# A change to a kernel

A Trainium2 kernel in raw Bass for eight cores. Each change is traced through the code before it is run; then its result is given, and at the end why.

## The inputs

From the reference program:

~~~python
D_MODEL = 1024
BATCH = 1
SEQ = 1024
DEPTH = 2
CHUNK = 64
HEAD_DIM = 64
A_HEADS = 8
A_LEFT_CHUNKS = 8
A_MAX_REL = 256
B_Q_HEADS = 8
B_KV_HEADS = 2
B_GROUP = B_Q_HEADS // B_KV_HEADS
B_WINDOW = 128
B_LEFT_CHUNKS = B_WINDOW // CHUNK - 1
ROPE_THETA = 10000.0
RMS_EPS = 1e-6
WIDTH_A = A_HEADS * HEAD_DIM
WIDTH_B = B_Q_HEADS * HEAD_DIM
KV_WIDTH_B = B_KV_HEADS * HEAD_DIM
SPLITS = (WIDTH_A, WIDTH_A, WIDTH_A, WIDTH_A, WIDTH_B, KV_WIDTH_B, KV_WIDTH_B, WIDTH_B, D_MODEL, D_MODEL)
D_IN = sum(SPLITS)
kernel_name = "hybrid_chunked_relbias_swa_sink_gated_merge"
_drawn_inputs = setup_inputs
def setup_inputs(seed: int = 0) -> dict:
    key = jax.random.key(seed)
    ks = jax.random.split(key, 10)
    x = jax.random.normal(ks[0], (BATCH, SEQ, D_MODEL), jnp.float32)
    offsets = jax.random.randint(ks[1], (BATCH,), 0, 100000, dtype=jnp.int32)
    positions = offsets[:, None] + jnp.arange(SEQ, dtype=jnp.int32)[None, :]
    norm_g = 1.0 + 0.05 * jax.random.normal(ks[2], (DEPTH, D_MODEL), jnp.float32)
    w_in = jax.random.normal(ks[3], (DEPTH, D_MODEL, D_IN), jnp.float32) * D_MODEL ** -0.5
    rel_bias = 0.5 * jax.random.normal(ks[4], (DEPTH, A_HEADS, 2 * A_MAX_REL + 1), jnp.float32)
    sinks = 0.5 * jax.random.normal(ks[5], (DEPTH, B_Q_HEADS), jnp.float32)
    w_a_out = jax.random.normal(ks[6], (DEPTH, WIDTH_A, D_MODEL), jnp.float32) * WIDTH_A ** -0.5
    w_b_out = jax.random.normal(ks[7], (DEPTH, WIDTH_B, D_MODEL), jnp.float32) * WIDTH_B ** -0.5
    w_out = jax.random.normal(ks[8], (DEPTH, D_MODEL, D_MODEL), jnp.float32) * D_MODEL ** -0.5
    final_g = 1.0 + 0.05 * jax.random.normal(ks[9], (D_MODEL,), jnp.float32)
    return {"x": x, "positions": positions, "norm_g": norm_g, "w_in": w_in,
            "rel_bias": rel_bias, "sinks": sinks, "w_a_out": w_a_out,
            "w_b_out": w_b_out, "w_out": w_out, "final_g": final_g}
def setup_inputs(seed=0):
    import zlib
    import numpy as np
    out = dict(_drawn_inputs(seed))
    spreads = {}
    factors = {'norm_g': 6.359, 'sinks': 8.0}
    for name, (base, spread) in spreads.items():
        noise = np.random.default_rng([zlib.crc32(name.encode()), seed]).standard_normal(out[name].shape)
        drawn = base * np.exp(spread * noise) if base else spread * noise
        out[name] = __import__('jax').numpy.asarray(drawn.astype(out[name].dtype))
    for name, factor in factors.items():
        out[name] = (out[name] * factor).astype(out[name].dtype)
    return out
~~~

## The kernel

This version passes the check below. Parts that the changes do not touch are left out, as marked.

~~~python
from collections import namedtuple
from contextlib import ExitStack
import concourse.bass as bass
import numpy as np
from concourse import mybir
F32 = mybir.dt.float32
F32R = mybir.dt.float32r
I32 = mybir.dt.int32
ACT = mybir.ActivationFunctionType
ALU = mybir.AluOpType
CORES = 8
P = 128
DEPTH = 2
SEQ = 1024
D = 1024
CHUNK = 64
HD = 64
HEADS = 8
LEFT = {"A": 4, "B": 1}
A_MAX_REL = 256
WIDTH = HEADS * HD
KV_HEADS = 2
KVW = KV_HEADS * HD
HALF = HD // 2
# ... lines 25 to 29 left out
KC = D // P
ST = SEQ // P
HP = HEADS // 2
COL = dict(zip(("qA", "kA", "vA", "zA", "qB", "kB", "vB", "zB", "gA", "gB"),
               np.cumsum([0, WIDTH, WIDTH, WIDTH, WIDTH, WIDTH, KVW, KVW, WIDTH, D]).tolist()))
QT = ([3, 4, 5, 6, 7], [7])
KT = ([0, 1, 2, 3, 4, 5, 6, 7], [3, 4, 5, 6, 7])
KBT = ([2, 3, 4, 5, 6, 7], [6, 7])
NQ = [len(q) * P for q in QT]
NA = 3
NB = 5 * P
HT = ([3, 4, 5, 6, 7, 0, 1, 2], [3, 4, 5, 6, 7])
HT0 = (0, len(HT[0]))
ROOTS = [(0, [3], 1), (0, [4], 2), (0, [5], 3), (0, [6, 7], 5), (0, [0, 1, 2], 8),
         (1, [3, 4, 5], 26), (1, [6, 7], 28), (2, [7], 32)]
ROOT1 = 5
SW = (LEFT["A"] + 1) * P
TW = 2 * A_MAX_REL + 1
EXT = SW + P - 1
# ... lines 49 to 54 left out
    units = []
    for l in range(DEPTH):
        i = 0
        for which in "AB":
# ... lines 59 to 66 left out
OF_LAYER = [[t for t in UNITS if t.l == l] for l in range(DEPTH)]
END = [OF_LAYER[l][-1].g + 1 for l in range(DEPTH)]
FIRST_B = [[t for t in OF_LAYER[l] if t.which == "B"][0].i for l in range(DEPTH)]
# ... lines 70 to 74 left out
BLOCKS = [[("vA", 0), ("vA", 1), ("kA", 0), ("qA", 0), ("kA", 1), ("qA", 1), ("kA", 2), ("qA", 2), ("vA", 2), ("vA", 3),
# ... lines 76 to 82 left out
NW = len(BLOCKS[0])
W = {(l, *b): l * NW + i for l in range(DEPTH) for i, b in enumerate(BLOCKS[l])}
def block_id(n):
    kind, i = BLOCKS[n // NW][n % NW]
# ... lines 87 to 102 left out
PIECES, PN = [], {}
def add_piece(l, kind, a, b, blocks, tiles):
    PN[l, kind, a, b] = len(PIECES)
# ... lines 106 to 108 left out
    return [add_piece(l, "V", half, t, [("vA", 2 * half), ("vA", 2 * half + 1)], [t]) for t in tiles]
# ... lines 110 to 115 left out
def qb_pieces(l, half):
    tiles = ([3, 4], [5, 6], [7]) if l == 0 else ([7],)
    return [add_piece(l, "QB", half, i, [("qB", 2 * half), ("qB", 2 * half + 1)], ts) for i, ts in enumerate(tiles)]
# ... lines 119 to 132 left out
V_FIRST = [v_pieces(0, 0, HT[0]), None]
# ... lines 134 to 143 left out
V_FIRST[1] = [n for t in HT[1] for half in range(2) for n in v_pieces(1, half, [t])]
QA = [add_piece(1, "QA", half, 0, [("qA", 2 * half), ("qA", 2 * half + 1)], [7]) for half in range(2)]
# ... lines 146 to 160 left out
LAG_T, LAG_V, LAG_Y = 2, 3, 4
# ... lines 162 to 169 left out
for x in PIECES:
    if x.n in ENDS:
        latest[x.l] = OUT_AT[x.n] = max(latest[x.l], ENDS[x.n] + (x.kind in STAGED))
def rank(kinds):
    no, out = 0, {}
    for x in PIECES:
        if x.kind in kinds:
# ... lines 177 to 183 stand in the diff
    return [x.n for x in PIECES if x.l == l and x.kind in STAGED and ENDS.get(x.n) == s]
def out_at(l, s):
    return [x.n for x in PIECES if x.l == l and OUT_AT.get(x.n) == s]
FIRST_USE, LAST_PIECE = {}, {}
for x in PIECES:
# ... lines 189 to 222 left out
O_UNITS = ([(c, t) for c in range(4) for t in ([3, 4, 5], [6, 7])], [(c, [7]) for c in range(4)])
def last_unit(l, b):
    which, p = "AB"[b // HP], b % HP
# ... lines 226 to 231 left out
def build(nc, x, positions, norm_g, weights, rel_bias, sinks, final_g, rope_freq, pad, out):
    ctx = ExitStack()
    with ctx:
        base = (nc.sbuf_base + 1023) // 1024 * 1024 - 512
        def at(name, shape, dt, kb):
            return nc.alloc_sbuf_tensor_at(name, shape, dt, offset=base + int(kb * 1024))
        def sem(name):
            return ctx.enter_context(nc.semaphore(name))
        def wait(eng, s, value):
            if value > 0:
                eng.wait_ge(s, value)
# ... lines 243 to 249 left out
        xt = at("xt", [P, ST, D], F32, 156)
        xr = at("xr", [P, NB // P, D], F32, 136)
        xs7 = at("xs7", [P, D], F32, 108)
        junk = [at("junk0", [P, 2, D], F32, 128), at("junk1", [P, 2, 256], F32, 60), at("junk2", [P, 2, 256], F32, 102)]
        table = at("table", [DEPTH * HEADS, TW], F32, 136)
# ... lines 255 to 271 stand in the diff
        rc = [at("rc0", [P, 512], F32, 156), at("rc1", [P, 256], F32, 100)]
        rs = [at("rs0", [P, 512], F32, 158), at("rs1", [P, 256], F32, 186.5)]
        ya = at("ya", [P, HP, NB], F32, 178)
        yb = at("yb", [P, HP, NB], F32, 88)
        z_act = [at(f"z_act{i}", [P, NB], F32, 170 + 2.5 * i) for i in range(2)]
        yg = [[at("yg_hi", [P, KC, NB], F32R, 136), at("yg_lo", [P, KC, NB], F32R, 156)],
              None]
        mg = [[at("mg0_hi", [P, KC, NB], F32R, 40), at("mg0_lo", [P, KC, NB], F32R, 88)],
# ... lines 280 to 287 left out
        pad_bc = at("pad_bc", [P, SEQ], F32R, 196)
# ... lines 289 to 294 left out
        ones = at("ones", [P, P], F32R, 205.5)
# ... lines 296 to 309 left out
        acc = ctx.enter_context(nc.psum_tensor("acc", [P, 8, 512], F32))
        ext_dram = nc.dram_tensor("ext_dram", [DEPTH * HEADS, EXT + 1], F32, kind="Internal").ap()
# ... lines 312 to 314 left out
        x_in = [sem(f"x_in{m}") for m in range(ST)]
        x_res = [sem(f"x_res{m}") for m in range(ST)]
# ... lines 317 to 354 left out
        def used(n):
# ... lines 356 to 358 left out
            kind, b = BLOCKS[l][i]
# ... lines 360 to 374 left out
        def bank(n):
            return acc[:, 5 + n % 3, :]
        def turned(n):
            return bank(n).rearrange("p (b s) -> p b s", b=2)
        def rows_of(u):
            return slice(u * HD, u * HD + HD)
        def s_of(t):
            return s_buf[t.l][t.i % len(s_buf[t.l])]
        def s_pair(t):
            return s_of(t)[:, 0:528].rearrange("p (u c) -> p u c", u=2)
        def scores_psum(t):
            if t.which == "A":
                return flat(0)[:, P:P + len(t.keys) * P]
            return acc[:, t.i % 2, :].rearrange("p (u c) -> p u c", u=2)
        def head(t):
            return t.l * HEADS + 2 * t.p + t.u
        def tr_bank(g):
            return acc[:, 2 + g % 2, :]
        def y_place(t, u):
            cols = slice((t.m - QT[t.l][0]) * P, (t.m - QT[t.l][0] + 1) * P)
            if t.l == 1:
                return y1[rows_of(u), t.p + (HP if t.which == "B" else 0), :]
            return (ya if t.which == "A" else yb)[rows_of(u), t.p, cols]
# ... lines 398 to 405 left out
        def v_piece(t, m):
            return PN[t.l, "V", t.p // 2, m]
        def k_cols(x):
            if x.l == 1:
                return slice(320 * x.b, 320 * x.b + 320)
            return slice(0, NA * P) if x.b == 0 else slice(NA * P + 320 * (x.b - 1), NA * P + 320 * x.b)
        def k_moving(x):
            return [h[:, :, :] for h in hTa] if x.l == 0 and x.b == 0 else h_cols(x.b - (x.l == 0))
        def k_buffer(x):
            return k_st[x.l][x.a % 2 if x.l == 0 else x.a]
# ... lines 416 to 421 left out
        GA, BA, GB, BB = [acc[:, 2 * i:2 * i + 2, 0:320] for i in (0, 1, 3, 2)]
# ... lines 423 to 428 left out
        def last_of_pair(l, which, p):
            return [t for t in UNITS if (t.l, t.which, t.p) == (l, which, p)][-1]
        block = ctx.enter_context(nc.Block())
        @block.sync
        def _(sp):
            x_v = x.rearrange("(m p) c -> p m c", p=P)
            def load(n):
                if FORMER[n] is not None:
                    sp.wait_ge(*used(FORMER[n]))
                elif n >= OUT1:
                    sp.wait_ge(av_done, OF_LAYER[1][FIRST_B[1]].g)
# ... lines 440 to 442 left out
                elif n >= 18:
                    sp.wait_ge(av_done, OF_LAYER[0][FIRST_B[0]].g)
# ... lines 445 to 449 left out
            def load_bias(h):
                sp.wait_ge(bias_out[0 if h < BIAS_BUFS else 1 if h < HEADS else 2], 16)
                sp.dma_start(bias[h % BIAS_BUFS][:, :], bias_dram[h]).then_inc(bias_in[h % BIAS_BUFS], 16)
            def bias_rows(i, first, end):
                src = bass.AP(ext_dram.tensor, first * (EXT + 1) + P - 1, [[EXT + 1, end - first], [-1, P], [1, SW]])
                sp.dma_start(bias_dram[first:end], src).then_inc(bias_out[i], 16)
# ... lines 456 to 465 left out
            sp.dma_start(nsink, sinks.to_broadcast([P, DEPTH * HEADS])).then_inc(sinks_in, 16)
# ... lines 467 to 480 left out
            def steps(l):
                for s in range(STEP0[l], STEPS[l]):
# ... lines 483 to 488 left out
                    for h in range(l * HEADS + BIAS_BUFS, (l + 1) * HEADS):
                        former = last_of_head(h - BIAS_BUFS)
                        if former.i == s:
                            sp.wait_ge(mx_done, former.g + 1)
                            load_bias(h)
            steps(0)
            for n in range(LATE0, NW - 2):
                load(n)
                if n == LATE0 + 8:
                    sp.wait_ge(yg_l, 2 * HP)
# ... lines 499 to 508 left out
            sp.wait_ge(qk_done, END[1])
# ... lines 510 to 512 left out
            for half in range(2):
                sp.wait_ge(fin_y, half + 1)
# ... lines 515 to 518 left out
        def _(pool):
# ... lines 520 to 525 left out
            def split_hi(n):
                if hi_engine(n) == "pool":
                    raw, hi, _ = w_parts(n)
                    pool.wait_ge(*landed(n))
                    pool.tensor_scalar(hi, raw, 1.0, 1.0, ALU.mult, ALU.mult).then_inc(hi_pool, 1)
            def split_lo(n):
                if lo_engine(n) == "pool":
                    raw, hi, lo = w_parts(n)
                    pool.wait_ge(*hi_done(n))
                    pool.tensor_tensor(lo, raw, hi.bitcast(F32), ALU.subtract).then_inc(lo_pool, 1)
# ... lines 536 to 564 left out
            def sinks_of(t):
                former = t.g - len(s_buf[t.l])
                if t.i >= len(s_buf[t.l]):
                    pool.wait_ge(tr_done, GROUP0[former + 1])
# ... lines 569 to 590 left out
            def steps(l):
                units = OF_LAYER[l]
# ... lines 593 to 615 left out
        def _(pe):
            def mm3(dst, stat, mov, first, last):
                pe.matmul(dst, stat[0], mov[0], start=first, stop=False)
                pe.matmul(dst, stat[0], mov[1], start=False, stop=False)
                return pe.matmul(dst, stat[1], mov[0], start=False, stop=last)
            def h_transposes(l, i):
                pe.wait_ge(xs_done, HT0[l] + i + 1)
                if i >= 2:
                    pe.wait_ge(ht_lo, HT0[l] + i - 1)
                elif l == 1:
                    pe.wait_ge(x_new, 5 + i)
                t = HT[l][i]
                src = xs7[:, :] if l == 1 and t == QT[1][0] else x_tile(l, t)
# ... lines 629 to 642 stand in the diff
                    pe.wait_ge(g2_out, G2_NO[m])
            def piece(n, first, end):
                x = PIECES[n]
                if first == 0:
                    for w in x.blocks:
# ... lines 648 to 651 left out
                for c in range(first, end):
                    j, k = divmod(c, KC)
                    if x.tiles[0] is None:
                        mov = k_moving(x) if x.kind == "K" else h_cols(x.b)
                        mm = mm3(bank(n)[:, 0:mov[0].shape[2]], w_one(x.blocks[0], k), [v[:, k, :] for v in mov],
                                 k == 0, k == KC - 1)
                    elif whole(x.blocks[0]):
                        mm = pe.matmul(bank(n)[:, 0:256], h7[:, k, :], whole_pair(x.blocks[0], k), start=k == 0, stop=k == KC - 1)
                    else:
# ... lines 661 to 663 left out
                        mm = mm3(bank(n)[:, 256 * j:256 * j + 256], [v[:, k, :] for v in h_rows(t)],
                                 w_pair(x.blocks[0], k), k == 0, k == KC - 1)
                if end == KC * len(x.tiles):
                    mm.then_inc(pj_done, 1)
            def turn(n):
# ... lines 669 to 671 left out
                for cb in range(wide // P):
                    for j in range(len(x.tiles)):
                        mm = pe.transpose(turned(n)[:, cb, j * P:j * P + P],
                                          rc[x.l][:, j * wide + cb * P:j * wide + cb * P + P], ident[:, :])
                mm.then_inc(rt_ps, 1)
            def qk(t):
                if t.g == END[0]:
                    pe.wait_ge(ht_lo, HT0[1] + len(HT[1]))
                    pe.wait_ge(h7_set, 1)
                if t.i == 0 and t.l == 0:
                    pe.wait_ge(masks_set, MASK_STEPS)
# ... lines 683 to 697 stand in the diff
                        if a < own:
                            end = min(b, own)
                            pe.matmul(scores_psum(t)[:, a:end], ones[:, :], pad_bc[:, t.keys[0] * P + a:t.keys[0] * P + end],
                                      start=False, stop=False)
                        mm = pe.matmul(dst, q[:, 1, :], k[:, k0 + a:k0 + b], start=False, stop=True)
                    mm.then_inc(qk_done, 1)
                    return
# ... lines 705 to 715 stand in the diff
                                       start=part == 0, stop=part == 1)
                mm.then_inc(qk_done, 1)
            def tr(t):
                pe.wait_ge(pr_done, t.g + 1)
                for i, (first, k) in enumerate(parts_of(t)):
                    g = GROUP0[t.g] + i
                    wait(pe, pl_done, g - 1)
                    if t.which == "A":
                        for j in range(k):
                            a = (first + j) * P
                            mm = pe.transpose(tr_bank(g)[:, j * P:j * P + P], s_of(t)[:, a:a + P], ident[:, :])
                    else:
                        for j in range(2):
                            for u in range(2):
                                mm = pe.transpose(tr_bank(g)[:, (2 * j + u) * P:(2 * j + u + 1) * P],
                                                  s_pair(t)[:, u, j * P:j * P + P], ident[:, :])
# ... lines 732 to 737 stand in the diff
                    for j, m in enumerate(t.keys):
                        v = v_tile(t.l, t.p // 2, m)[:, t.p % 2, 2 * t.u:2 * t.u + 2, :].rearrange("p i c -> p (i c)")
                        mm = pe.matmul(acc[:, 4, 0:256], v, pt[t.g % 2][:, j, :, :], start=j == 0,
                                       stop=j == len(t.keys) - 1)
                else:
                    for u in range(2):
                        for j, m in enumerate(t.keys):
                            v = vb_st[t.l][:, m - KBT[t.l][0], t.p // 2, 1 - u:3 - u, :].rearrange("p i c -> p (i c)")
                            mm = pe.matmul(acc[:, 4, 256 * u:256 * u + 256], v, ptb[t.g % 2][:, j, :, u, :],
                                           start=j == 0, stop=j == 1)
                mm.then_inc(av_done, 1)
            def steps(l):
                units = OF_LAYER[l]
# ... lines 751 to 761 left out
            def gates_and_branches():
                pe.wait_ge(mx_done, END[0])
                pe.wait_ge(pl_done, GROUP0[END[0]])
                pe.wait_ge(pj_out, max(v for n, v in OUT_NO.items() if PIECES[n].l == 0))
                for i in range(KC):
                    for br, name in enumerate(("gA", "gB")):
                        n = W[0, name, i]
                        pe.wait_ge(*split_done(n))
                        wait(pe, sig_done, 2 * (i - 1) + br + 1)
                        for h in range(2):
                            mov = h_cols(h)
                            for k in range(KC):
                                mm = mm3((GA, GB)[br][:, h, :], w_one(n, k), [v[:, k, :] for v in mov], k == 0, k == KC - 1)
                        mm.then_inc(g_done, 1)
                    n = W[0, "ab", i]
                    pe.wait_ge(*split_done(n))
                    if i == 0:
                        pe.wait_ge(y_done, END[0])
                        pe.wait_ge(yg_l, 2 * HP)
                    for br in range(2):
                        wait(pe, mm_done, 3 * (i - 1) + br + 1)
                        for h in range(2):
                            for k in range(4):
                                mov = [v[:, 4 * br + k, 320 * h:320 * h + 320] for v in yg[0]]
                                mm = mm3((BA, BB)[br][:, h, :], w_one(n, 4 * br + k), mov, k == 0, k == 3)
                        mm.then_inc(yo_done, 1)
            def out_products():
                for f, (c, tiles) in enumerate(O_UNITS[0]):
# ... lines 790 to 796 left out
                    for j, t in enumerate(tiles):
                        rows = slice((t - NA) * P, (t - NA + 1) * P)
                        for k in range(KC):
                            if f == 0 and j == 0:
                                pe.wait_ge(mg_l, k + 1)
                            mm = mm3(o_psum(0, f)[:, 256 * j:256 * j + 256], [v[:, k, rows] for v in mg[0]], w_pair(n, k),
                                     k == 0, k == KC - 1)
                    mm.then_inc(o_done, 1)
# ... lines 805 to 818 left out
            for i in range(len(HT[1])):
                for half in range(2):
                    piece(V_FIRST[1][2 * i + half], 0, KC)
                if i + 2 < len(HT[1]):
                    h_transposes(1, i + 2)
# ... lines 824 to 830 stand in the diff
                if c >= 2:
                    pe.wait_ge(mg_h, KC + c - 1)
                for i in range(2):
                    mm = pe.transpose(merge_psum(c)[:, i * P:i * P + P], merged_row[:, 2 * c + i, :], ident[:, :])
                mm.then_inc(mt_ps, 1)
            def out_row(f, chunks):
# ... lines 837 to 842 left out
                for k in chunks:
                    pe.wait_ge(mg_h, KC + k // 2 + 1)
                    mm = pe.matmul(o_psum(1, f)[:, 0:256], mg[1][:, k, :], whole_pair(n, k), start=k == 0, stop=k == KC - 1)
                return mm
            for c, br in BRANCH_ORDER:
# ... lines 848 to 850 left out
                pe.wait_ge(zy_done, 2 * HP + 4 * br + 4)
                if c >= 2:
                    pe.wait_ge(mm_done, 3 * (KC + c - 2) + br + 1)
                for k in range(4):
                    mm = pe.matmul(branch_psum(c, br), y1[:, 4 * br + k, :], whole_pair(n, 4 * br + k), start=k == 0, stop=k == 3)
                mm.then_inc(yo_done, 1)
# ... lines 857 to 865 left out
        def _(act):
            copy = ACT.Copy
            n_squares = [0]
            def squares(l, t, c0, cols, part):
                wait(act, sq_done, n_squares[0] - 1)
# ... lines 871 to 873 left out
            def root(i):
                l, tiles, _ = ROOTS[i]
# ... lines 876 to 878 left out
            def split_hi(n):
                if hi_engine(n) == "act":
                    raw, hi, _ = w_parts(n)
                    act.wait_ge(*landed(n))
                    act.activation(hi, raw, copy).then_inc(hi_act, 1)
            def h_hi(l, i):
                t, no = HT[l][i], HT0[l] + i
                act.wait_ge(ht_ps, no + 1)
                act.activation(h_rows(t)[0], flat(i % 2).rearrange("p (k s) -> p k s", k=KC), copy).then_inc(ht_hi, 1)
            def evac_hi(n):
                x, ps = PIECES[n], bank(n)
                if x.kind in STAGED:
# ... lines 891 to 897 stand in the diff
                        act.wait_ge(av_done, last_of_pair(0, "A", 1).g + 1)
                    src = ps[:, 0:256].rearrange("p (j u c) -> p j u c", j=2, u=2)
                    ins = act.activation(v_tile(x.l, x.a, x.tiles[0])[:, :, 0:4:3, :], src, copy)
                elif x.kind == "K":
                    if x.l == 0 and x.a >= 2:
                        act.wait_ge(qk_done, last_of_pair(0, "A", x.a - 2).g + 1)
                    cols = k_cols(x)
                    for u in range(2):
                        ins = act.activation(k_buffer(x)[u][rows_of(u), cols], ps[rows_of(u), 0:cols.stop - cols.start], copy)
# ... lines 907 to 914 left out
                elif x.kind == "KV":
                    w = len(x.tiles) * P
                    cols = slice((x.tiles[0] - KBT[x.l][0]) * P, (x.tiles[0] - KBT[x.l][0]) * P + w)
                    for u in range(2):
                        src = ps[rows_of(u), 0:w]
                        act.activation(kb_st[x.l][rows_of(u), u, u, cols], src, copy)
                        ins = act.activation(kb_st[x.l][rows_of(1 - u), u, 1 - u, cols], src, copy)
                elif x.kind == "QB":
                    if x.l == 0:
                        act.wait_ge(qk_done, last_of_pair(0, "A", 2 + x.a).g + 1)
                    w = len(x.tiles) * P
# ... lines 926 to 936 stand in the diff
                        act.wait_ge(qk_done, OF_LAYER[0][FIRST_B[0]].g)
                    else:
                        act.wait_ge(zy_done, b - 1)
                    ins = act.activation(z_act[b % 2][:, 320 * half:320 * half + 320], ps[:, 0:320], ACT.Tanh, scale=0.5)
                ins.then_inc(pj_hi, 1)
            def z2_out_of(n):
                f = PIECES[n].a
                act.wait_ge(rt_ps, STAGE_NO[n])
                act.activation(z_row[:, 2 * f:2 * f + 2, :], turned(n)[:, :, 0:P], copy, scale=0.5).then_inc(z2_out, 1)
            def g2_out_of(n):
                x = PIECES[n]
                act.wait_ge(pj_done, n + 1)
                act.activation(gate_row[x.a][:, 2 * x.b:2 * x.b + 2, :],
                               bank(n)[:, 0:256].rearrange("p (k s) -> p k s", k=2), ACT.Tanh, scale=0.5).then_inc(g2_out, 1)
            def staged_hi(n):
                x = PIECES[n]
                if x.kind == "KV":
# ... lines 954 to 960 stand in the diff
                    act.activation(rc[1][:, :], bank(n)[:, 0:256], ACT.Tanh, scale=0.5).then_inc(z2_tanh, 1)
            def exps(t):
                i = t.g % 8
                act.wait_ge(mx_done, t.g + 1)
                if t.which == "A":
                    s = s_of(t)[:, 0:len(t.keys) * P]
                    act.activation(s, s, ACT.Exp, bias=nmax[:, i, 0:1], scale=-1.0,
                                   accum_out=esum[:, i, 0:1]).then_inc(ex_done, 1)
                    return
                for u in range(2):
                    s = s_pair(t)[:, u, 0:2 * P + 1]
# ... lines 972 to 977 stand in the diff
                    act.wait_ge(tr_done, g + 1)
                    if t.which == "A":
                        dst, src = pt[t.g % 2][:, first:first + k, 0, :], tr_bank(g)[:, 0:k * P].rearrange("p (n c) -> p n c", c=P)
                    else:
                        dst, src = ptb[t.g % 2][:, :, 0, :, :], tr_bank(g).rearrange("p (j u c) -> p j u c", j=2, u=2)
                    act.activation(dst, src, copy).then_inc(ph_done, 1)
            def y_out(t):
# ... lines 985 to 991 stand in the diff
                act.activation(yg[0][0][:, b, :], y_block(0, b), copy, scale=0.5).then_inc(yg_h, 1)
            def steps(l):
                units = OF_LAYER[l]
                for s in range(STEP0[l], STEPS[l]):
                    if 0 <= s < len(units):
                        exps(units[s])
                    for n in out_at(l, s):
                        {"Z2": z2_out_of, "G2": g2_out_of}.get(PIECES[n].kind, evac_hi)(n)
# ... lines 1000 to 1033 left out
            act.wait_ge(y_done, END[0])
            for b in range(2 * HP):
                gated_hi(b)
            for i in range(KC):
                for br in range(2):
                    act.wait_ge(g_done, 2 * i + br + 1)
                    wait(act, mm_done, 3 * (i - 1) + (1 if br == 0 else 3))
                    act.activation(halves(gate[br][:, :]), (GA, GB)[br], ACT.Tanh, scale=0.5).then_inc(sig_done, 1)
                act.wait_ge(mm_done, 3 * i + 3)
                act.activation(mg[0][0][:, i, :], merged[i % 2][:, :], copy, scale=0.5).then_inc(mg_h, 1)
# ... lines 1044 to 1073 left out
        def _(dve):
# ... lines 1075 to 1113 left out
            def inverse_root(i):
                l, tiles, sq = ROOTS[i]
# ... lines 1116 to 1130 left out
            def over_rms(l, i):
                t = HT[l][i]
                dst = xs7[:, :] if l == 1 and t == QT[1][0] else x_tile(l, t)
                dve.scalar_tensor_tensor(out=dst, in0=x_tile(l, t), scalar=rstd[:, l, t:t + 1], in1=norm_row[l][:, :],
                                         op0=ALU.mult, op1=ALU.mult).then_inc(xs_done, 1)
            def h_lo(l, i):
                hi, lo = h_rows(HT[l][i])
                dve.wait_ge(ht_hi, HT0[l] + i + 1)
                dve.tensor_tensor(lo, flat(i % 2).rearrange("p (k s) -> p k s", k=KC), hi.bitcast(F32),
                                  ALU.subtract).then_inc(ht_lo, 1)
            def split_lo(n):
                if lo_engine(n) == "dve":
                    raw, hi, lo = w_parts(n)
                    dve.wait_ge(*hi_done(n))
                    dve.tensor_tensor(lo, raw, hi.bitcast(F32), ALU.subtract).then_inc(lo_dve, 1)
            def evac_lo(n):
                x, ps = PIECES[n], bank(n)
                dve.wait_ge(pj_hi, OUT_NO[n])
                if x.kind == "V":
                    v = v_tile(x.l, x.a, x.tiles[0])
                    ins = dve.tensor_tensor(v[:, :, 1:3, :], ps[:, 0:256].rearrange("p (j u c) -> p j u c", j=2, u=2),
                                            v[:, :, 0:4:3, :].bitcast(F32), ALU.subtract)
                elif x.kind == "K":
                    cols = k_cols(x)
                    for u in range(2):
                        k = k_buffer(x)[u]
                        ins = dve.tensor_tensor(k[rows_of(1 - u), cols], ps[rows_of(u), 0:cols.stop - cols.start],
                                                k[rows_of(u), cols].bitcast(F32), ALU.subtract)
                elif x.kind == "Q":
                    cols = slice(320 * x.b, 320 * x.b + 320)
                    for u in range(2):
                        q, src = q_st[0][x.a % 2][u], ps[rows_of(u), 0:320]
                        hi = q[rows_of(u), 0, cols].bitcast(F32)
                        dve.tensor_tensor(q[rows_of(u), 1, cols], src, hi, ALU.subtract)
                        ins = dve.tensor_tensor(q[rows_of(1 - u), 0, cols], src, hi, ALU.subtract)
                elif x.kind == "KV":
                    w = len(x.tiles) * P
                    cols = slice((x.tiles[0] - KBT[x.l][0]) * P, (x.tiles[0] - KBT[x.l][0]) * P + w)
                    for u in range(2):
                        src, hi = ps[rows_of(u), 0:w], kb_st[x.l][rows_of(u), u, u, cols].bitcast(F32)
                        dve.tensor_tensor(kb_st[x.l][rows_of(u), u, 1 - u, cols], src, hi, ALU.subtract)
                        ins = dve.tensor_tensor(kb_st[x.l][rows_of(1 - u), u, u, cols], src, hi, ALU.subtract)
                elif x.kind == "QB":
                    w = len(x.tiles) * P
                    c0 = (x.tiles[0] - QT[x.l][0]) * P
                    for u in range(2):
# ... lines 1177 to 1188 stand in the diff
                ins.then_inc(pj_out, 1)
            def rope(n):
                x = PIECES[n]
                nt, wide, t0 = len(x.tiles), 4 if x.kind == "KV" else 8, x.tiles[0]
                ps = bank(n).rearrange("p (m g c) -> p m g c", m=2, c=HALF)[:, 0:nt, 0:wide, :]
                dve.wait_ge(pj_done, n + 1)
                wait(dve, rt_ps, STAGE_NO[n] - 1)
                both = [v[x.l][:, 0:nt * wide * HALF] for v in (rc, rs)]
                for dst, tb in zip(both, (cos_t, sin_t)):
                    dve.tensor_tensor(dst.rearrange("p (m g c) -> p m g c", m=nt, c=HALF), ps,
                                      tb[:, t0:t0 + nt, :].unsqueeze(2).to_broadcast([P, nt, wide, HALF]),
# ... lines 1200 to 1205 stand in the diff
                        dve.tensor_tensor(v[:, :, :, i, :], src, v[:, :, :, 1, :].bitcast(F32), ALU.subtract)
                dve.wait_ge(rope_m, 2 * ROPE_NO[n])
                c4, s4 = [v.rearrange("p (g t c) -> p g t c", t=2, c=HALF) for v in both]
                dve.tensor_tensor(c4[:, :, 0, :], c4[:, :, 0, :], s4[:, :, 1, :], ALU.subtract)
                dve.tensor_tensor(c4[:, :, 1, :], c4[:, :, 1, :], s4[:, :, 0, :], ALU.add).then_inc(rope_o, 1)
            def staged(n):
                x = PIECES[n]
                if x.kind in ("KV", "QB"):
# ... lines 1214 to 1222 left out
            def maxes(t):
                i = t.g % 8
                if t.i >= len(s_buf[t.l]):
                    dve.wait_ge(tr_done, GROUP0[t.g - len(s_buf[t.l]) + 1])
                dve.wait_ge(qk_done, t.g + 1)
                if t.which == "A":
                    w = len(t.keys) * P
                    dve.wait_ge(bias_set, head(t) + 1)
                    dve.tensor_tensor_reduce(s_of(t)[:, 0:w], scores_psum(t), bias[head(t) % BIAS_BUFS][:, SW - w:SW],
                                             -SCALE, 3e38, ALU.add, ALU.min, nmax[:, i, 0:1]).then_inc(mx_done, 1)
                    return
                dve.wait_ge(sk_done, sum(a.which == "B" for a in UNITS[:t.g + 1]))
                mi = t.m - NA
                for u in range(2):
                    s = s_pair(t)[:, u, :]
                    ins = dve.tensor_tensor_reduce(s[:, 0:2 * P].rearrange("p (n c) -> p n c", n=2),
                                                   scores_psum(t)[:, u, :].rearrange("p (n c) -> p n c", n=2),
                                                   mask_b[:, mi:6:5 - mi, :], -SCALE, s[:, 2 * P:2 * P + 1],
                                                   ALU.add, ALU.min, nmax[:, i, u:u + 1])
                ins.then_inc(mx_done, 1)
            def recips(t):
                i = t.g % 8
                heads = slice(0, 1 if t.which == "A" else 2)
# ... lines 1246 to 1253 stand in the diff
                        src = tr_bank(g)[:, 0:k * P].rearrange("p (n c) -> p n c", c=P)
                    else:
                        hi, lo = [ptb[t.g % 2][:, :, part, :, :] for part in range(2)]
                        src = tr_bank(g).rearrange("p (j u c) -> p j u c", j=2, u=2)
                    dve.tensor_tensor(lo, src, hi.bitcast(F32), ALU.subtract).then_inc(pl_done, 1)
            def y_add(t, part):
                if part == 0:
                    dve.wait_ge(y_half, t.g + 1)
                else:
                    dve.wait_ge(y_mid, t.g + 1)
                for u in [t.u] if t.which == "A" else range(2):
                    c0 = (0 if t.which == "A" else 256 * u) + P * part
                    y = y_place(t, u)
                    ins = dve.tensor_tensor(y, acc[rows_of(u), 4, c0:c0 + P], y, ALU.add)
                ins.then_inc((y_mid, y_done)[part], 1)
            def gating(l, b):
                which, p = "AB"[b // HP], b % HP
                if l == 0:
# ... lines 1272 to 1278 stand in the diff
                hi, lo = [v[:, b, :] for v in yg[0]]
                dve.wait_ge(yg_h, b + 1)
                dve.scalar_tensor_tensor(out=lo, in0=y_block(0, b), scalar=0.5, in1=hi.bitcast(F32),
                                         op0=ALU.mult, op1=ALU.subtract).then_inc(yg_l, 1)
            def steps(l):
# ... lines 1284 to 1292 stand in the diff
                        y_add(units[s - LAG_Y], 0)
                    if 0 <= s < len(units):
                        recips(units[s])
                    if l == 0 and old:
                        y_add(units[s - LAG_Y], 1)
                    for n in out_at(l, s):
                        if n in OUT_NO:
                            evac_lo(n)
# ... lines 1301 to 1306 left out
                    if l == 0 and 0 <= s < TAB_STEPS:
                        wait(dve, tab, s)
# ... lines 1309 to 1335 left out
            dve.wait_ge(zy_done, 2 * HP)
            for b in range(2 * HP):
                gated_lo(b)
            for i in range(KC):
                m = merged[i % 2][:, :]
                for br in range(2):
                    dve.wait_ge(sig_done, 2 * i + br + 1)
                    dve.wait_ge(yo_done, 2 * i + br + 1)
                    if br == 0:
                        wait(dve, mg_h, i - 1)
# ... lines 1346 to 1350 left out
                dve.scalar_tensor_tensor(out=mg[0][1][:, i, :], in0=m, scalar=0.5, in1=mg[0][0][:, i, :].bitcast(F32),
                                         op0=ALU.mult, op1=ALU.subtract).then_inc(mg_l, 1)
            def residual(f):
                c, tiles = O_UNITS[0][f]
# ... lines 1355 to 1370 left out
            h_lo(1, 0)
            inverse_root(ROOT1 + 1)
            over_rms(1, 3)
            h_lo(1, 1)
# ... lines 1375 to 1382 stand in the diff
                    dve.tensor_copy(h7[:, :, :], flat((i + 2) % 2).rearrange("p (k s) -> p k s", k=KC)).then_inc(h7_set, 1)
            steps(1)
            dve.wait_ge(g2_out, len(G2))
            for c in range(4):
                cols = slice(2 * c, 2 * c + 2)
# ... lines 1388 to 1436 left out
~~~

## The check

Each version is built for the chip and then run in the instruction-level simulator with its race detector on. The run must end, and the outputs must be finite and agree with the reference within bounds. A version can fail by a data race, a semaphore race, a deadlock, NaN or inf, wrong values, a read of memory that it has not written, or a refusal by the build. The simulator fills memory that was never written with NaN and refuses most reads of bytes that still belong to an earlier tile.

## Change 1, to the kernel above

~~~diff
--- before.py
+++ after.py
@@ -177,7 +177,8 @@
             no += 1
             out[x.n] = no
     return out
-OUT_NO = rank(("V", "K", "Q", "KV", "QB", "QA", "Z"))
+HI_NO = rank(("V", "K", "Q", "KV", "QB", "QA", "Z"))
+OUT_NO = {n: i for n, i in HI_NO.items() if PIECES[n].l == 0}
 STAGE_NO, ROPE_NO = rank(STAGED), rank(("KV", "QB"))
 KV_NO, G2_NO, Z2_NO = rank(("KV",)), rank(("G2",)), rank(("Z2",))
 def staged_at(l, s):
@@ -255,17 +256,19 @@
         ext = at("ext", [DEPTH * HEADS, EXT], F32, 141)
         norm_row = [at("norm_row0", [P, D], F32, 96), at("norm_row1", [P, D], F32, 182)]
         k_st = [[[at(f"k0{q}{u}", [P, SEQ], F32R, (128, 160)[q] + 4 * u) for u in range(2)] for q in range(2)],
-                [[at(f"k1{q}{u}", [P, NB], F32R, 40 + 5 * q + 2.5 * u) for u in range(2)] for q in range(HP)]]
+                [at(f"k1{q}", [P, NB], F32, 40 + 2.5 * q) for q in range(HP)]]
         q_st = [[[at(f"q0{q}{u}", [P, 2, NB], F32R, (136, 168)[q] + 5 * u) for u in range(2)] for q in range(2)]]
-        q1_st = at("q1_st", [P, HEADS, 2, P], F32R, 144)
-        v_st = [at("v_st0", [P, ST, 2, 4, HD], F32R, 80), at("v_st1", [P, NB // P, HP, 4, HD], F32R, 156)]
+        q1_st = at("q1_st", [P, HP, P], F32, 144)
+        v_st = [at("v_st0", [P, ST, 2, 4, HD], F32R, 80), at("v_st1", [P, NB // P, HEADS, HD], F32, 156)]
         v_late = at("v_late", [P, NA, 2, 4, HD], F32R, 96)
         qb_st = [[at(f"qb0{i}", [P, 4, NB], F32R, (136, 160)[i]) for i in range(2)],
-                 [at(f"qb1{i}", [P, 4, P], F32R, 60 + 2 * i) for i in range(2)]]
-        kb_st = [at("kb0", [P, KV_HEADS, 2, 6 * P], F32R, 40), at("kb1", [P, KV_HEADS, 2, 2 * P], F32R, 96)]
-        vb_st = [at("vb0", [P, 6, KV_HEADS, 3, HD], F32R, 52), at("vb1", [P, 2, KV_HEADS, 3, HD], F32R, 183.5)]
+                 [at(f"qb1{i}", [P, 2, P], F32, 60 + 2 * i) for i in range(2)]]
+        kb_st = [at("kb0", [P, KV_HEADS, 2, 6 * P], F32R, 40), at("kb1", [P, KV_HEADS, 2 * P], F32, 96)]
+        vb_st = [at("vb0", [P, 6, KV_HEADS, 3, HD], F32R, 52), at("vb1", [P, 2, KV_HEADS, HD], F32, 183.5)]
         pt = [at(f"pt{i}", [P, 5, 2, P], F32R, 102 + 5 * i) for i in range(2)]
         ptb = [at(f"ptb{i}", [P, 2, 2, 2, P], F32R, 102 + 5 * i) for i in range(2)]
+        pt1 = [at(f"pt1{i}", [P, 5, P], F32, 102 + 5 * i) for i in range(2)]
+        ptb1 = [at(f"ptb1{i}", [P, 2, 2, P], F32, 102 + 5 * i) for i in range(2)]
         s_buf = [[at(f"s0{i}", [P, SW], F32, 146 + 2.5 * i) for i in range(4)],
                  [at(f"s1{i}", [P, SW], F32, 176 + 2.5 * i) for i in range(3)]]
         bias = [at(f"bias{i}", [P, SW], F32, 188 + 2.5 * i) for i in range(BIAS_BUFS)]
@@ -629,14 +632,16 @@
                 for k in range(KC):
                     mm = pe.transpose(flat(i % 2)[:, k * P:k * P + P], src[:, k * P:k * P + P], ident[:, :])
                 mm.then_inc(ht_ps, 1)
+            def out_of_bank(n):
+                pe.wait_ge(*((pj_out, OUT_NO[n]) if n in OUT_NO else (pj_hi, HI_NO[n])))
             def bank_free(n):
                 x, m = PIECES[n], n - 3
                 if m < 0:
                     return
                 if PIECES[m].l != x.l:
                     pe.wait_ge(x_new, 7 if n % 3 == 0 else 8)
-                elif m in OUT_NO:
-                    pe.wait_ge(pj_out, OUT_NO[m])
+                elif m in HI_NO:
+                    out_of_bank(m)
                 elif m in Z2_NO:
                     pe.wait_ge(z2_out, Z2_NO[m])
                 else:
@@ -683,15 +688,21 @@
                     pe.wait_ge(ht_lo, len(HT[0]))
                 if t.which == "A":
                     if t.m == QT[t.l][0] and t.u == 0:
-                        pe.wait_ge(pj_out, OUT_NO[PN[0, "Q", t.p, 1]] if t.l == 0 else
-                                   max(OUT_NO[PN[1, "QA", t.p // 2, 0]], OUT_NO[PN[1, "K", t.p, 1]]))
+                        for n in [PN[0, "Q", t.p, 1]] if t.l == 0 else [PN[1, "QA", t.p // 2, 0], PN[1, "K", t.p, 1]]:
+                            out_of_bank(n)
                     wait(pe, mx_done, t.g)
-                    if t.l == 0:
-                        q = q_st[0][t.p % 2][t.u][:, :, (t.m - NA) * P:(t.m - NA + 1) * P]
-                        k = k_st[0][t.p % 2][t.u]
-                    else:
-                        q, k = q1_st[:, 2 * t.p + t.u], k_st[1][t.p][t.u]
                     own, k0 = (len(t.keys) - 1) * P, (t.keys[0] - KT[t.l][0]) * P
+                    if t.l == 1:
+                        q, k = q1_st[rows_of(t.u), t.p, :], k_st[1][t.p][rows_of(t.u), :]
+                        for a, b in ((0, 384), (384, own + P)):
+                            pe.matmul(scores_psum(t)[:, a:b], q, k[:, a:b], start=True, stop=False)
+                            end = min(b, own)
+                            mm = pe.matmul(scores_psum(t)[:, a:end], ones[:, :],
+                                           pad_bc[:, t.keys[0] * P + a:t.keys[0] * P + end], start=False, stop=True)
+                        mm.then_inc(qk_done, 1)
+                        return
+                    q = q_st[0][t.p % 2][t.u][:, :, (t.m - NA) * P:(t.m - NA + 1) * P]
+                    k = k_st[0][t.p % 2][t.u]
                     for a, b in ((0, 384), (384, own + P)):
                         dst = scores_psum(t)[:, a:b]
                         pe.matmul(dst, q[:, 0, :], k[:, k0 + a:k0 + b], start=True, stop=False)
@@ -705,11 +716,16 @@
                 if t.m == QT[t.l][0] and t.p % 2 == 0:
                     half = t.p // 2
                     last = PN[t.l, "QB", half, 2 if t.l == 0 else 0]
-                    pe.wait_ge(pj_out, max(OUT_NO[last], OUT_NO[PN[t.l, "KV", 0, 6]]))
+                    out_of_bank(last)
+                    out_of_bank(PN[t.l, "KV", 0, 6])
                 wait(pe, mx_done, t.g if t.i == FIRST_B[t.l] else t.g - 1)
                 kv, k0 = t.p // 2, (t.keys[0] - KBT[t.l][0]) * P
                 rows = slice((t.m - QT[t.l][0]) * P, (t.m - QT[t.l][0] + 1) * P)
                 for u in range(2):
+                    if t.l == 1:
+                        mm = pe.matmul(scores_psum(t)[:, u, :], qb_st[1][t.p // 2][rows_of(u), t.p % 2, :],
+                                       kb_st[1][rows_of(u), kv, :], start=True, stop=True)
+                        continue
                     q = qb_st[t.l][t.p // 2][:, 2 * (t.p % 2) + u, rows]
                     for part in range(2):
                         mm = pe.matmul(scores_psum(t)[:, u, :], q, kb_st[t.l][:, kv, part, k0:k0 + 2 * P],
@@ -732,6 +748,21 @@
                     mm.then_inc(tr_done, 1)
             def av(t):
                 pe.wait_ge(pl_done, GROUP0[t.g + 1])
+                if t.l == 1:
+                    pe.wait_ge(y_half, t.g)
+                    if t.which == "A":
+                        for m in t.keys:
+                            out_of_bank(v_piece(t, m))
+                    for u in [t.u] if t.which == "A" else range(2):
+                        for j, m in enumerate(t.keys):
+                            if t.which == "A":
+                                v, p = v_st[1][:, m - NA, 2 * t.p + u, :], pt1[t.g % 2][:, j, :]
+                            else:
+                                v, p = vb_st[1][:, m - KBT[1][0], t.p // 2, :], ptb1[t.g % 2][:, j, u, :]
+                            c0 = 0 if t.which == "A" else 256 * u
+                            mm = pe.matmul(acc[0:HD, 4, c0:c0 + P], v, p, start=j == 0, stop=j == len(t.keys) - 1)
+                    mm.then_inc(av_done, 1)
+                    return
                 wait(pe, y_done, t.g)
                 if t.which == "A":
                     pe.wait_ge(pj_out, max(OUT_NO[v_piece(t, m)] for m in t.keys))
@@ -824,7 +855,7 @@
             steps(1)
             pe.wait_ge(mx_done, END[1])
             pe.wait_ge(pl_done, GROUP0[END[1]])
-            pe.wait_ge(y_done, END[1])
+            pe.wait_ge(y_half, END[1])
             pe.wait_ge(g2_out, len(G2))
             def merge_transposes(c):
                 pe.wait_ge(mm_done, 3 * (KC + c) + 3)
@@ -891,7 +922,19 @@
                     act.wait_ge(rt_ps, STAGE_NO[n])
                 else:
                     act.wait_ge(pj_done, n + 1)
-                if x.kind == "V":
+                if x.l == 1 and x.kind == "V":
+                    dst = v_st[1][:, x.tiles[0] - NA, 4 * x.a:4 * x.a + 4, :]
+                    ins = act.activation(dst, ps[:, 0:256].rearrange("p (h c) -> p h c", c=HD), copy)
+                elif x.l == 1 and x.kind == "K":
+                    ins = act.activation(k_buffer(x)[:, k_cols(x)], ps[:, 0:320], copy)
+                elif x.l == 1 and x.kind == "KV":
+                    for u in range(2):
+                        for kv in range(KV_HEADS):
+                            ins = act.activation(kb_st[1][rows_of(u), kv, :], ps[rows_of(kv), 0:2 * P], copy)
+                elif x.l == 1 and x.kind in ("QB", "QA"):
+                    dst = qb_st[1][x.a][:, :, :] if x.kind == "QB" else q1_st[:, 2 * x.a:2 * x.a + 2, :]
+                    ins = act.activation(dst, turned(n)[:, :, 0:P], copy)
+                elif x.kind == "V":
                     if x.l == 0 and x.a == 1 and x.tiles[0] < NA:
                         act.wait_ge(tab_act, 2)
                     elif x.l == 0 and x.a == 1:
@@ -926,11 +969,6 @@
                     c0 = (x.tiles[0] - QT[x.l][0]) * P
                     for u in range(2):
                         ins = act.activation(qb_st[x.l][x.a][rows_of(u), u:4:2, c0:c0 + w], turned(n)[rows_of(u), :, 0:w], copy)
-                elif x.kind == "QA":
-                    for u in range(2):
-                        h, src = slice(4 * x.a + u, 4 * x.a + 4, 2), turned(n)[rows_of(u), :, 0:P]
-                        act.activation(q1_st[rows_of(u), h, 0, :], src, copy)
-                        ins = act.activation(q1_st[rows_of(1 - u), h, 1, :], src, copy)
                 else:
                     b, half = x.a, x.b
                     if b < 2:
@@ -954,7 +992,8 @@
                     act.wait_ge(rope_m, 2 * ROPE_NO[n])
                     t0 = x.tiles[0] - KBT[x.l][0]
                     src = bank(n).rearrange("p (m i c) -> p m i c", m=2, c=HD)[:, :, 2:4, :]
-                    act.activation(vb_st[x.l][:, t0:t0 + 2, :, 1, :], src, copy).then_inc(vb_hi, 1)
+                    v = vb_st[x.l][:, t0:t0 + 2]
+                    act.activation(v if x.l == 1 else v[:, :, :, 1, :], src, copy).then_inc(vb_hi, 1)
                 elif x.kind == "Z2":
                     act.wait_ge(pj_done, n + 1)
                     act.wait_ge(rt_ps, STAGE_NO[n] - 1)
@@ -972,6 +1011,8 @@
                     ins = act.activation(s, s, ACT.Exp, bias=nmax[:, i, u:u + 1], scale=-1.0, accum_out=esum[:, i, u:u + 1])
                 ins.then_inc(ex_done, 1)
             def p_hi(t):
+                if t.l == 1:
+                    return
                 wait(act, av_done, t.g - 1)
                 for i, (first, k) in enumerate(parts_of(t)):
                     g = GROUP0[t.g] + i
@@ -985,7 +1026,8 @@
                 act.wait_ge(av_done, t.g + 1)
                 for u in [t.u] if t.which == "A" else range(2):
                     c0 = 0 if t.which == "A" else 256 * u
-                    ins = act.activation(y_place(t, u), acc[rows_of(1 - u), 4, c0:c0 + P], copy)
+                    src = rows_of(1 - u) if t.l == 0 else slice(0, HD)
+                    ins = act.activation(y_place(t, u), acc[src, 4, c0:c0 + P], copy)
                 ins.then_inc(y_half, 1)
             def gated_hi(b):
                 act.wait_ge(zy_done, b + 1)
@@ -1177,12 +1219,6 @@
                         q = qb_st[x.l][x.a]
                         ins = dve.tensor_tensor(q[rows_of(1 - u), u:4:2, c0:c0 + w], turned(n)[rows_of(u), :, 0:w],
                                                 q[rows_of(u), u:4:2, c0:c0 + w].bitcast(F32), ALU.subtract)
-                elif x.kind == "QA":
-                    for u in range(2):
-                        h, src = slice(4 * x.a + u, 4 * x.a + 4, 2), turned(n)[rows_of(u), :, 0:P]
-                        hi = q1_st[rows_of(u), h, 0, :].bitcast(F32)
-                        dve.tensor_tensor(q1_st[rows_of(u), h, 1, :], src, hi, ALU.subtract)
-                        ins = dve.tensor_tensor(q1_st[rows_of(1 - u), h, 0, :], src, hi, ALU.subtract)
                 else:
                     z = z_act[x.a % 2][:, 320 * x.b:320 * x.b + 320]
                     ins = dve.scalar_tensor_tensor(out=z, in0=z, scalar=1.0, in1=ps[:, 0:320], op0=ALU.add, op1=ALU.mult)
@@ -1200,6 +1236,7 @@
                                       ALU.mult).then_inc(rope_m, 1)
                 if x.kind == "KV":
                     dve.wait_ge(vb_hi, KV_NO[n])
+                if x.kind == "KV" and x.l == 0:
                     v = vb_st[x.l][:, t0 - KBT[x.l][0]:t0 - KBT[x.l][0] + 2]
                     src = bank(n).rearrange("p (m i c) -> p m i c", m=2, c=HD)[:, :, 2:4, :]
                     for i in (0, 2):
@@ -1246,8 +1283,18 @@
                 dve.wait_ge(ex_done, t.g + 1)
                 dve.reciprocal(rinv[:, i, heads], esum[:, i, heads]).then_inc(ri_done, 1)
             def p_lo(t):
+                if t.l == 1:
+                    wait(dve, av_done, t.g - 1)
                 for i, (first, k) in enumerate(parts_of(t)):
                     g = GROUP0[t.g] + i
+                    if t.l == 1:
+                        dve.wait_ge(tr_done, g + 1)
+                        if t.which == "A":
+                            dst, src = pt1[t.g % 2][:, first:first + k, :], tr_bank(g)[:, 0:k * P].rearrange("p (n c) -> p n c", c=P)
+                        else:
+                            dst, src = ptb1[t.g % 2][:, :, :, :], tr_bank(g).rearrange("p (j u c) -> p j u c", j=2, u=2)
+                        dve.tensor_copy(dst, src).then_inc(pl_done, 1)
+                        continue
                     dve.wait_ge(ph_done, g + 1)
                     if t.which == "A":
                         hi, lo = [pt[t.g % 2][:, first:first + k, part, :] for part in range(2)]
@@ -1272,7 +1319,7 @@
                     dve.wait_ge(pj_out, OUT_NO[PN[0, "Z", b, 1]])
                 else:
                     dve.wait_ge(z2_out, b // 2 + 1)
-                dve.wait_ge(y_done, last_of_pair(l, which, p).g + 1)
+                dve.wait_ge(y_done if l == 0 else y_half, last_of_pair(l, which, p).g + 1)
                 y = y_block(l, b)
                 dve.tensor_tensor(y, y, z_act[b % 2][:, :] if l == 0 else z_row[:, b, :], ALU.mult).then_inc(zy_done, 1)
             def gated_lo(b):
@@ -1284,9 +1331,6 @@
                 units = OF_LAYER[l]
                 for s in range(STEP0[l], STEPS[l]):
                     old = 0 <= s - LAG_Y < len(units)
-                    if l == 1 and old:
-                        y_add(units[s - LAG_Y], 0)
-                        y_add(units[s - LAG_Y], 1)
                     if 0 <= s < len(units):
                         maxes(units[s])
                     if l == 0 and old:
@@ -1375,8 +1419,6 @@
             for i in range(len(HT[1])):
                 if i == 1:
                     over_rms(1, 4)
-                for half in range(2):
-                    evac_lo(V_FIRST[1][2 * i + half])
                 if i + 2 < len(HT[1]):
                     h_lo(1, i + 2)
                 if HT[1][min(i + 2, len(HT[1]) - 1)] == QT[1][0] and i + 2 < len(HT[1]):
~~~

### Trace

1. The hunks in order.
   - Ranks: `HI_NO` takes the old numbering, and `OUT_NO` keeps only layer 0.
   - Buffers: `k1`, `q1_st`, `v_st1`, `qb1`, `kb1`, `vb1` become plain F32 and smaller; `pt1` and `ptb1` are added at 102 and 107.
   - PE: `out_of_bank` waits on `pj_out` or `pj_hi`. `qk` for layer 1 uses 64-row operands into banks 0 and 1. `av` for layer 1 writes `acc[0:HD, 4, ...]` and waits on `y_half`. The tail wait becomes `y_half`.
   - ACT: new layer 1 evacuations for V, K, KV, QB, QA; a new vb shape; `p_hi` returns for layer 1; `y_out` reads partitions 0 to 63.
   - DVE: the QA low part is removed, the vb low part is limited to layer 0, `p_lo` copies for layer 1, gating waits on `y_half`, and `y_add` and the first V `evac_lo` calls go.

2. Semaphore numbering. Is `OUT_NO` still the count of `pj_out`? `rank` numbers in the order of `PIECES`, and filtering keeps the layer 0 numbers. The layer 1 `evac_lo` is skipped by `if n in OUT_NO`. `pj_hi` is incremented once per `evac_hi`, which matches `HI_NO`. `gates_and_branches` takes a maximum over layer 0 only. `ph_done` stops at its layer 0 count, and only layer 0 `p_lo` waits on it. The counts hold in the printed lines. A layer 1 `pj_out` wait in a left-out line cannot be seen.

3. K and Q of layer 1. `k_buffer(x)` gives `k_st[1][x.a]`, now one tensor [128, 640]. `k_cols` gives 0:320 and 320:640, so two pieces fill it. QA half 0 writes `q1_st[:, 0:2]` and half 1 writes `2:4`. Block cb of half a is pair 2a+cb, with head u on `rows_of(u)`. `q1_st[rows_of(t.u), t.p, :]` and `k_st[1][t.p][rows_of(t.u), :]` start on the same partition, 0 or 64. The `pj_hi` waits on the QA piece and on K piece 1 cover these; K piece 0 has an earlier number if it precedes piece 1. Both waits name the bytes read.

4. A scores. For unit m=7, keys are 3 to 7, so `own` = 512. Ranges are (0, 384) and (384, 640). `scores_psum` starts at column 128 of `flat(0)`, so the first range fills bank 0 up to 512 and the second lies in bank 1, columns 0:256. Padding goes to 0:384 and 384:512. Is any start flag clearing a live sum? Each bank gets one start, then one accumulation, and the operand pair in each is of one dtype. Columns 512:640 get no `stop=True`. The Trainium skill's PSUM page says that the last flag has no observable effect, so values stand; whether the simulator minds is not settled there. The padding matmul has K=128, so it is not another tile of the 64-row mode. The next head, on rows 64 to 127, starts only after `wait(pe, mx_done, t.g)`.

5. KV and vb. For each u and kv, ACT copies `ps[rows_of(kv), 0:256]` into `kb_st[1][rows_of(u), kv, :]`, which covers all 128 partitions. V goes `[P, 2, 2, 64]` to `vb_st[1][:, 0:2]`, the same shape. ACT reads after `rope_m`; DVE then waits on `vb_hi` before `rope_o`, so the turn does not overwrite V. `pj_hi` of that KV piece comes after `vb_hi` on ACT, and `qk` waits on it. This path is ordered.

6. B scores. The new lines are:
   `mm = pe.matmul(scores_psum(t)[:, u, :], qb_st[1][t.p // 2][rows_of(u), t.p % 2, :], kb_st[1][rows_of(u), kv, :], start=True, stop=True)`, inside `for u in range(2)` and ended by `continue`.
   For u=0 the operands are on partitions 0 to 63: K=64, row tile 0. For u=1 they are on 64 to 127: K=64, row tile 64. The output is `acc[:, t.i % 2, :]` split `(u c)`, so u=0 writes columns 0:256 and u=1 columns 256:512 of the same 2 KiB bank, both on all 128 partitions. Does anything stand between them? The waits come before the loop and the increment after it. Two matmuls of different row tiles are thus issued back to back into one bank and all four quadrants. TensorE is in order, but by the Trainium skill's TensorE page, tiles of different row groups run concurrently, about 4 ns apart. Queue order does not separate their writes.

7. Is that overlap allowed? The Trainium skill's PSUM page says different row tiles cannot access one bank at the same time, that software must synchronise them, and that the measured result is a collision error from four fp32 columns up, even on one engine. Here each has 256 columns. Disjoint columns do not help, since the bank and quadrant are what collide. The replaced form had 128-row operands for both heads and both parts, so it had no row tiles. B units of layer 1 with p = 0, 1, 2, 3 all repeat it: t.i 8 to 11 if the eight A heads come first, on banks 0, 1, 0, 1.

8. Do the first start bits matter? u=1 starts after the u=0 group has its single matmul issued, and nothing accumulates after it. In serial execution the numbers would be right, so wrong sums are not the leading result; the conflict is.

9. Probabilities. `p_lo` for layer 1 waits `av_done` t.g-1, so unit t.g-2 has left `pt1[t.g % 2]`; then `tr_done` g+1; then it copies and increments `pl_done`. `tr` waits `pl_done` g-1 before reusing `tr_bank(g)`. The shapes [P, k, P] and [P, 2, 2, P] match. The region overlaps `mg0_lo` (88 to 108) and `xs7` (108 to 112), last read by PE before the layer 1 transposes whose `tr_done` gates the copy. Region reuse closes.

10. AV. V pieces fill `v_st1[:, m-3, 4a:4a+4]`, and the read takes head 2p+u after `out_of_bank(v_piece(t, m))`. The output is [64, 128] in bank 4, K=128, so all are one row tile. B puts u=1 at column 256, after the u=0 group is complete. `y_half` t.g means that ACT has read the former unit. The last layer 0 `y_add` is covered by PE's earlier `y_done, END[0]`.

11. y. `y_out` writes `rows_of(u)` from partitions 0 to 63, the only writer of `y1` now. Gating waits `y_half` of the pair's last unit, then multiplies in place. The removed `y_add` calls took `y_mid` and `y_done` with them, and the printed layer 1 waits on `y_done` now name `y_half`. No deadlock shows.

12. Weighing. Values, counts, shapes and reuse close in the printed lines. What remains open is step 6: two unseparated matmuls from row tiles 0 and 64 into one PSUM bank, present on every schedule, and met in the first B unit of layer 1. A lesser doubt is the missing stop on columns 512:640. The forecast is a PSUM bank conflict, with some room for the check not modelling row tiles, in which case the version would pass.

Verdict before the run: it fails with a data race (chance of passing: 35 in 100).

### Result

The version failed with a data race.

~~~text
PsumBankConflict: PSUM bank conflict (core 0): PE WRITE(acc) and the earlier PE WRITE(acc) both use PSUM bank 0, partitions 0-31, and nothing orders them: the earlier instruction is PE instruction #4888 and engine PE is only synchronized with PE instructions through #4867. PSUM collision: two Tensor Engine matmuls from different row tiles (stationary operands at SBUF partitions 0 and 64, tiling mode 64x128) write the same PSUM bank quadrant (partitions 0-127 and 0-127) without ordering. The PE array runs different row tiles of one tiling mode concurrently; on trn2 this is NRT error 1004 (PSUM_COLLISION) at 4 or more fp32 columns per matmul and silently wrong sums at 1-2 columns.
Prior Instruction I-6706 :  PE Matmult wait:S[mx_done]>=68 out=[dt.float32@acc_set:[[4096, 128], [1, 256]]] in=[dt.float32@kb1_90_set:[[512, 64], [1, 256]], dt.float32@qb10_87_set:[[256, 64], [1, 128]]] start_tensor_calc=True stop_tensor_calc=True tile_size=(64, 128) tile_position=(0, 0) 
Current Instruction I-6707 :  PE Matmult out=[dt.float32@acc_set+256:[[4096, 128], [1, 256]]] in=[dt.float32@kb1_90_set+32768:[[512, 64], [1, 256]], dt.float32@qb10_87_set+16384:[[256, 64], [1, 128]]] start_tensor_calc=True stop_tensor_calc=True tile_size=(64, 128) tile_position=(64, 0)  update:S[qk_done]++1
~~~

## Trying a fix

Step 6 found this fault. Instructions I-6706 and I-6707 are its u=0 and u=1 matmuls at tile positions (0, 0) and (64, 0); `mx_done`>=68 marks the first B unit of layer 1, `t.i` 8. Each head needs its own bank, freed by the former unit.

~~~diff
--- before.py
+++ after.py
@@ -389,4 +389,6 @@
             if t.which == "A":
                 return flat(0)[:, P:P + len(t.keys) * P]
+            if t.l == 1:
+                return acc[:, 0:2, 0:256]
             return acc[:, t.i % 2, :].rearrange("p (u c) -> p u c", u=2)
         def head(t):
@@ -719,5 +721,5 @@
                     out_of_bank(last)
                     out_of_bank(PN[t.l, "KV", 0, 6])
-                wait(pe, mx_done, t.g if t.i == FIRST_B[t.l] else t.g - 1)
+                wait(pe, mx_done, t.g if t.l == 1 or t.i == FIRST_B[t.l] else t.g - 1)
                 kv, k0 = t.p // 2, (t.keys[0] - KBT[t.l][0]) * P
                 rows = slice((t.m - QT[t.l][0]) * P, (t.m - QT[t.l][0] + 1) * P)
~~~

Head 0 now writes only bank 0 and head 1 only bank 1, while DVE reads the same [P, 2, 256] view. Every layer 1 B unit reuses both banks, so it waits for `mx_done` at `t.g`, as the A units do; the former maxes need no later PE work in the printed order. The main risks are a later layer 1 fault that the first one hid, or a left-out wait on `y_done` or `pj_out`. Chance of passing: 77 in 100.

The patched version passed the check.

The run confirms that separate banks, with the wait at `t.g`, remove the reported conflict, and that the check finds no second fault behind it; the patched version was not run on a chip. It is a cure. It gives up the overlap of one B unit's score matmuls with the maxes of the former unit in layer 1. The two hunks were not tested apart. The forecast's "in the printed order" rests partly on left-out lines of PE's `steps`.

## Why change 1 failed

The deciding rule is the one that step 7 names, taken for row tiles of one tiling mode: different row tiles of one tiling mode may not access one PSUM bank and quadrant at the same time, and software has to keep them apart. Before the change both heads used operands of all 128 rows, so there were no row tiles to separate, and layer 0 may keep its shared bank. A chip would be harmed: error 1004 was measured on trn2 from four fp32 columns up, and here there are 256. This kernel on a chip: not run.

The trace in hindsight. The forecast was right. Steps 6 and 7 decided it and hold. Step 11's "the only writer of `y1` now" is likely false: gating writes `y_block(l, b)` in place, whose definition is not printed and is likely `y1`. Step 3 rested on an "if" about piece order, step 7 on "if the eight A heads come first"; the message's wait value agrees with the latter. Step 4's missing `stop=True` on columns 512:640 and step 12's doubt whether the check models row tiles are both settled: the patched version keeps the former and passes, and the message names the row tiles.

To carry over. When matmul operands cover fewer than 128 rows and start at different partitions, such as 64-row ones at partitions 0 and 64, check that matmuls from different row tiles of one tiling mode never write one PSUM bank and quadrant unless a wait for the earlier one's completion or an explicit drain stands between them; disjoint columns and TensorE queue order are not enough.
